# A change to a kernel

A Trainium2 kernel in Tile. Each change is traced through the code before it is run; then its result is given, and at the end why.

## The inputs

From the reference program:

~~~python
D_MODEL = 1024
BATCH = 1
SEQ = 512
DEPTH = 2
GRID_W = 64
CTX_LEN = 256
N_EVEN = (DEPTH + 1) // 2
N_ODD = DEPTH // 2
HEAD_DIM = 64
ATT_HEADS = D_MODEL // (2 * HEAD_DIM)
KV_HEADS = ATT_HEADS // 4
Q_DIM = ATT_HEADS * HEAD_DIM
KV_DIM = KV_HEADS * HEAD_DIM
ATT_COLS = Q_DIM + 2 * KV_DIM
WINDOW = 128
BLOCK = 128
SPAN = BLOCK + 2 * WINDOW
AXIS_DIM = HEAD_DIM // 2
ROPE_BASE = 10000.0
RWKV_N = 64
RWKV_HEADS = D_MODEL // (2 * RWKV_N)
RWKV_DIM = RWKV_HEADS * RWKV_N
DECAY_LORA = 64
ICLR_LORA = 64
GATE_LORA = 128
RWKV_COLS = 3 * RWKV_DIM + DECAY_LORA + ICLR_LORA + GATE_LORA
RWKV_SPLITS = [RWKV_DIM, 2 * RWKV_DIM, 3 * RWKV_DIM,
               3 * RWKV_DIM + DECAY_LORA, 3 * RWKV_DIM + DECAY_LORA + ICLR_LORA]
IN_COLS = ATT_COLS + RWKV_COLS
FOURIER_GROUPS = 4
D_FF = 4 * D_MODEL
N_MOD = 6
NORM_EPS = 1e-6
GN_EPS = 64e-5
NEG_INF = -1e30
kernel_name = "hybrid_swa_rwkv7_fnet_dit"
_drawn_inputs = setup_inputs
def setup_inputs(seed: int = 0) -> dict:
    key = jax.random.key(seed)
    ks = iter(jax.random.split(key, 40))
    nrm = lambda shape, s: jax.random.normal(next(ks), shape, jnp.float32) * s
    uni = lambda shape: jax.random.uniform(next(ks), shape, jnp.float32, 0.0, 0.6)
    D = D_MODEL
    return {
        "x": nrm((BATCH, SEQ, D), 1.0),
        "c": nrm((BATCH, D), 1.0),
        "ctx": nrm((BATCH, CTX_LEN, D), 1.0),
        "c_ctx": nrm((D,), 1.0),
        "ada_w": nrm((DEPTH, D, N_MOD * D), 0.5 * D ** -0.5),
        "ada_b": nrm((DEPTH, N_MOD * D), 0.01),
        "norm1_g": 1.0 + nrm((DEPTH, D), 0.02),
        "norm2_g": 1.0 + nrm((DEPTH, D), 0.02),
        "mix_w_in": nrm((N_EVEN, D, IN_COLS), D ** -0.5),
        "mix_w_out": nrm((N_EVEN, Q_DIM + RWKV_DIM, D), (Q_DIM + RWKV_DIM) ** -0.5),
        "attn_sink": nrm((N_EVEN, ATT_HEADS), 0.5),
        "shift_mu_prev": uni((N_EVEN, RWKV_COLS)),
        "shift_mu_next": uni((N_EVEN, RWKV_COLS)),
        "decay_w0": nrm((N_EVEN, 2, RWKV_DIM), 0.5),
        "decay_w2": nrm((N_EVEN, 2, DECAY_LORA, RWKV_DIM), 0.1),
        "iclr_a0": nrm((N_EVEN, 2, RWKV_DIM), 0.5),
        "iclr_a2": nrm((N_EVEN, 2, ICLR_LORA, RWKV_DIM), 0.1),
        "gate_g2": nrm((N_EVEN, GATE_LORA, RWKV_DIM), GATE_LORA ** -0.5),
        "key_kk": 0.85 + nrm((N_EVEN, RWKV_DIM), 0.05),
        "key_ka": 1.0 + nrm((N_EVEN, RWKV_DIM), 0.05),
        "bonus_rk": nrm((N_EVEN, RWKV_HEADS, RWKV_N), 0.1),
        "lnx_g": 1.0 + nrm((N_EVEN, RWKV_DIM), 0.02),
        "lnx_b": nrm((N_EVEN, RWKV_DIM), 0.01),
        "fourier_w_out": nrm((N_ODD, D, D), D ** -0.5),
        "mlp_w1": nrm((DEPTH, D, D_FF), D ** -0.5),
        "mlp_w2": nrm((DEPTH, D_FF, D), D_FF ** -0.5),
        "final_g": 1.0 + nrm((D,), 0.02),
    }
def setup_inputs(seed=0):
    import zlib
    import numpy as np
    out = dict(_drawn_inputs(seed))
    spreads = {}
    factors = {'ctx': 3.378,
     'norm1_g': 8.0,
     'norm2_g': 18.454,
     'attn_sink': 8.0,
     'decay_w2': 4.517,
     'key_kk': 200.0,
     'key_ka': 55.536,
     'lnx_g': 200.0,
     'lnx_b': 200.0,
     'final_g': 21.271,
     'decay_w0': 7.11,
     'iclr_a0': 6.245,
     'fourier_w_out': 4.443}
    for name, (base, spread) in spreads.items():
        noise = np.random.default_rng([zlib.crc32(name.encode()), seed]).standard_normal(out[name].shape)
        drawn = base * np.exp(spread * noise) if base else spread * noise
        out[name] = __import__('jax').numpy.asarray(drawn.astype(out[name].dtype))
    for name, factor in factors.items():
        out[name] = (out[name] * factor).astype(out[name].dtype)
    return out
~~~

## The kernel

This version passes the check below. Parts that the changes do not touch are left out, as marked.

~~~python
import numpy as np
import concourse.bass as bass
import concourse.tile as tile
from concourse import mybir
F32 = mybir.dt.float32
F32R = mybir.dt.float32r
AF = mybir.ActivationFunctionType
ALU = mybir.AluOpType
AX = mybir.AxisListType
PSUM = bass.MemoryType.PSUM
DRAM = bass.MemoryType.DRAM
D, T, C = 1024, 512, 256
SGB, STB = 10, 5
TC = T + C
# ... lines 15 to 81 left out
    for pp in range(128):
# ... lines 83 to 103 left out
def host(inp):
# ... lines 105 to 128 left out
    put("a0", col(f["iclr_a0"][0].reshape(-1)))
    put("kkk", col(f["key_kk"][0]))
    put("kka", col(f["key_ka"][0]))
    put("rk", col(f["bonus_rk"][0].reshape(-1)))
# ... lines 133 to 135 left out
    put("cc", np.concatenate([col(f["c"][0]), col(f["c_ctx"])], 1))
# ... lines 137 to 141 left out
    a0, a1 = f["ada_w"][0], f["ada_w"][1]
    r["adaA"] = np.stack([a0[:, o : o + 512].reshape(4, 2, 128, 512).transpose(0, 2, 1, 3).reshape(4, 128, 1024) for o in (0, 1024)])
    colT = lambda w, o: w[:, o : o + 128].T
    r["adaM"] = np.concatenate([a0[:, o : o + 256].reshape(2, 4, 128, 256).transpose(0, 2, 1, 3).reshape(2, 128, 1024) for o in (512, 1536)])
    r["adaT"] = np.stack([colT(a0, o + 128 * i) for i in range(2) for o in (768, 1792)])
    r["crow"] = np.concatenate([f["c"][0], f["c_ctx"]])[None]
    r["adaB"] = np.stack([colT(a0, 2048 + 128 * i) for i in range(32)] + [colT(a1, 128 * i) for i in range(48)])
    win = f["mix_w_in"][0]
    tiles = [win[:, rw + o : rw + o + 128] for o in order]
# ... lines 151 to 154 left out
    rows = [np.concatenate([wo[64 * j : 64 * j + 64], wo[256 + 64 * j : 320 + 64 * j]]) for j in range(4)]
    wo2 = np.concatenate(rows + [wo[512:]])
# ... lines 157 to 171 left out
def body(tc, I, out, dbg=None):
    nc = tc.nc
    from contextlib import ExitStack
    es = ExitStack()
    act, dve, pool, pe = nc.scalar, nc.vector, nc.gpsimd, nc.tensor
    const = es.enter_context(tc.tile_pool(name="const", bufs=1))
# ... lines 178 to 186 stand in the diff
    cst = const.tile([128, NC1], F32, name="cst")
    nc.scalar.dma_start(cst, I["cst"][:, :NC1])
    def K(name):
        a, b = _CST[name]
        return cst[:, a:b]
    ident = K("ident")
    ones1 = K("ones")
    identr = const.tile([128, 128], F32R, name="identr")
    act.copy(identr, ident)
    mSr = const.tile([128, 384], F32R, name="mSr")
    ngt = wp.tile([128, 384], F32, tag="st", bufs=STB, name="ngt")
    nc.scalar.dma_start(ngt, I["cst"][:, _CST["mS"][0] : _CST["mS"][1]])
# ... lines 199 to 208 left out
    dve.tensor_scalar(hb, vec[:, _VEC["w0"][0] : _VEC["a0"][1]], 0.5, None, ALU.mult)
# ... lines 210 to 218 left out
    act.activation(sg_, V(vec, "cc"), AF.Tanh, scale=0.5)
    dve.tensor_scalar(sg_, sg_, 0.5, 0.5, ALU.mult, ALU.add)
    for w in range(2):
        dve.tensor_tensor(sT[:, :, w], sg_[:, 8 * w : 8 * w + 8], V(vec, "cc", 8 * w, 8), ALU.mult)
    sB = const.tile([128, 1024], F32, name="sB")
    dmae = [nc.sync, nc.scalar]
    def hq(name):
        return h2("op", F32R, name=name)
    def loadh(ap):
        st = wp.tile([128, 512], F32, tag="st", bufs=STB, name="st")
        nc.sync.dma_start(st, ap)
        return st
    def split_w(parts, op=False):
        r = []
        for st in parts:
# ... lines 234 to 242 left out
    def load(ap):
        return [loadh(ap[:, 512 * o : 512 * o + 512]) for o in range(2)]
    def mm3(o, w, k, x, first, last):
        sl = slice(128 * (k % 4), 128 * (k % 4) + 128)
        whi, wlo = w[k // 4][0][:, sl], w[k // 4][1][:, sl]
        pe.matmul(o, whi, x[0], start=first, stop=False)
        pe.matmul(o, whi, x[1], start=False, stop=False)
        pe.matmul(o, wlo, x[0], start=False, stop=last)
    NI = {}
    def after(key):
        return tc.issue_after(NI[key].ins) if key else ExitStack()
    def norm_rows(pool_, xs, n, tag, pg="E", pt="E", eng=None, bcast=True):
        if isinstance(xs, dict):
            acc = [xs.pop("a"), xs.pop("q")]
        else:
            acc = None
            for k in range(8):
                sq = h2(pt, shape=(128, n), name="sq")
                act.activation(sq, xs[k], AF.Square)
                if acc is None:
                    acc = sq
                else:
                    a2 = h2(pt, shape=(128, n), name="sqa")
# ... lines 266 to 270 left out
        for i in range(nt):
            for j, a in enumerate(acc):
                NI["p1"] = pe.matmul(p1[:, i : i + 1], a[:, 128 * i : 128 * i + 128], ones1, start=j == 0, stop=j == len(acc) - 1)
# ... lines 274 to 276 left out
        pool.tensor_tensor(rs[:, :nt], ms[:, :nt], pw.to_broadcast([128, nt]), ALU.pow)
# ... lines 278 to 280 left out
        for i in range(nt):
            NI["p2"] = pe.matmul(p2[:, 128 * i : 128 * i + 128], rs[:, i : i + 1].to_broadcast([128, 128]), ident, start=True, stop=True)
        rb = h2(pg, shape=(128, n), name="rb")
        act.copy(rb, p2[:, :n])
        return rb
    def mod_split(pool_, x, rb, a, b, hi, lo, n, pg="E"):
        t = h2(pg, shape=(128, n), name="ht")
        dve.scalar_tensor_tensor(t, x, a, rb, ALU.mult, ALU.mult)
# ... lines 289 to 299 stand in the diff
    def ada_bg(upto):
        while ada_state["i"] < upto:
# ... lines 302 to 308 stand in the diff
                    act.activation(st, st, AF.Identity, accum_out=ad2[:, i, u : u + 1])
                else:
                    dve.tensor_tensor_reduce(st, st, su, 1.0, col if u else V(vec, "adb", i), ALU.mult, ALU.add, col)
            ada_state["i"] += 1
            if i == NPA - 1:
                pool.tensor_tensor(adv[:, :NPA], ad2[:, :, 0], ad2[:, :, 1], ALU.add)
                pool.tensor_tensor(adv[:, :NPA], adv[:, :NPA], V(vec, "adb", 0, NPA), ALU.add)
    p1 = ExitStack()
    H = es.enter_context(tc.tile_pool(name="H", bufs=1, reuse_waits="tile"))
    HB = {"E": 8, "op": 24, "sg": SGB, "ed": 4}
    def h2(tag, dt=F32, shape=(128, 512), name="h2"):
        return H.tile(list(shape), dt, tag=tag, bufs=HB[tag], name=name)
    wpn = [0]
    def wpg(dt=F32, shape=(128, 512), name="wpg"):
        wpn[0] += 1
        return wp.tile(list(shape), dt, tag=("whi", "wlo")[wpn[0] % 2], bufs=3, name=name)
    def sub(t, base, dims):
        a = t[:]
        return bass.AP(tensor=a.tensor, offset=a.offset + base, ap=[a.ap[0]] + dims)
    es0 = ExitStack()
    P0 = es0.enter_context(tc.tile_pool(name="P0", bufs=1, reuse_waits="tile"))
    GRP = 3
    st0, xs, cs_, wg = [], [], [], []
    for g in range(2):
        for i in range(4):
            for k in range(2):
                st = h2("op", name="st0")
                nc.sync.dma_start(st, I["adaA"][g, i][:, 512 * k : 512 * k + 512])
                st0.append(st)
        if g == 0:
            for k in range(8):
                t = h2("sg", name=f"x{k}")
                nc.sync.dma_start(t, I["xT"][k])
                xs.append(t)
    mark("ada0")
    bc = lambda c, n: c.unsqueeze(2).to_broadcast([128, n, 2])
    def arow(w, n, pt, pa, mats):
        for k in range(8):
            pe.matmul(pa[0:2, 0 : 128 * n], sT[:, k, :], mats[k], start=(k == 0), stop=(k == 7))
        row = h2("op", shape=(2, 128 * n), name="row")
        act.copy(row, pa[0:2, 0 : 128 * n])
        for u in range(n):
            pe.transpose(pt[:, w, u, :], row[:, 128 * u : 128 * u + 128], ident[0:2, 0:2])
    def aab(pt, j, n):
        js = slice(j, j + n)
# ... lines 354 to 356 left out
    pt = pst("iv", (128, 2, 4, 2))
    arow(0, 4, pt, pst("ch"), st0[0:8])
    rbx = norm_rows(P0, xs, T, "rk", "op")
    arow(1, 4, pt, pst("ch"), st0[8:16])
    aab(pt, 0, 4)
    for m in range(GRP):
        w = []
        for st in load(I["win"][m]):
            hi = P0.tile([128, 512], F32R, tag="gh", bufs=2 * GRP, name="gh")
            lo = P0.tile([128, 512], F32R, tag="gl", bufs=2 * GRP, name="gl")
# ... lines 367 to 370 left out
    for k in range(8):
        t = P0.tile([128, C], F32, name=f"c{k}")
        nc.sync.dma_start(t, I["cT"][k])
        cs_.append(t)
    adaT = []
    sC = P0.tile([128, 1024], F32, name="sC")
# ... lines 377 to 387 stand in the diff
    hx, hc = [], []
    gl_ = [pst("mm") for m in range(GRP)]
    gc_ = [pst(t) for t in ("rk", "ch", "ch")]
    def gctx(m):
        return gc_[m][:, :C]
    def lat(j):
        hi, lo = h2("op", F32R, name="hhi"), h2("op", F32R, name="hlo")
        mod_split(P0, xs[j], rbx, AB0[:, j, 2:3], AB0[:, j, 0:1], hi, lo, T, "op")
        hx.append((hi, lo))
        for m in range(GRP):
            mm3(gl_[m], wg[m], j, hx[j], j == 0, j == 7)
    hct = []
    def con(j):
        if j % 2 == 0:
            hct.append((h2("E", F32R, (128, 2, C), "hchi"), h2("E", F32R, (128, 2, C), "hclo")))
# ... lines 403 to 405 left out
        act.activation(h, h, AF.Identity, scale=AB0[:, j, 3:4], bias=AB0[:, j, 1:2])
# ... lines 407 to 409 left out
        for m in range(GRP):
            mm3(gctx(m), wg[m], j, hc[j], j == 0, j == 7)
    sums = P0.tile([128, 4, 4], F32, name="sums")
    def asum(i, w, eng):
        o = sums[:, i // 2, 2 * (i % 2) + w : 2 * (i % 2) + w + 1]
        if eng is dve:
            jd = P0.tile([128, 1024], F32, tag="jd", bufs=1, name="jd")
            dve.tensor_tensor_reduce(jd, adaT[4 + i], (sB, sC)[w], 1.0, 0.0, ALU.mult, ALU.add, o)
        else:
            jk = P0.tile([128, 1024], F32, tag="jk", bufs=2, name="jk")
            pool.tensor_tensor(jk, adaT[4 + i], (sB, sC)[w], ALU.mult)
            act.activation(jk, jk, AF.Identity, accum_out=o)
# ... lines 422 to 426 left out
    for j in range(4):
        lat(j)
    pt = pst("iv", (128, 2, 2, 2))
    for w in range(2):
        arow(w, 2, pt, pst("rk"), [adaT[2 * w + k // 4][:, 256 * (k % 4) : 256 * (k % 4) + 256] for k in range(8)])
    aab(pt, 4, 2)
    rbc = norm_rows(P0, cs_, C, "rk", "op", eng=pool)
    for j in range(4):
        con(j)
    for j in (4, 5):
        lat(j)
# ... lines 438 to 445 left out
    for j in (6, 7):
        lat(j)
# ... lines 448 to 453 left out
    P = p1.enter_context(tc.tile_pool(name="P", bufs=1, reuse_waits="tile"))
    def z3(name="z3", dt=F32, shape=(128, TC)):
        return P.tile(list(shape), dt, tag="z3", bufs=5, name=name)
    def p4(shape, name="p4", dt=F32):
        return P.tile(list(shape), dt, tag="p4", bufs=2, name=name)
    def cpg(name, shape=(128, 512)):
        return P.tile(list(shape), F32, tag="cp", bufs=7, name=name)
    def inproj(m, ctx=True):
        if m < GRP:
            return gl_[m], gctx(m)
        mark(f'proj{m}')
# ... lines 465 to 471 stand in the diff
            for k in range(8):
                mm3(pc[:, :C], w, k, hc[k], k == 0, k == 7)
        return pl, pc
    def shifted(m, z, pl, pc=None):
# ... lines 476 to 482 stand in the diff
    SPL = {}
    def spill(kind, hp, z, w0=0):
        if kind not in SPL:
            SPL[kind] = dr.tile([6, 128, 4, 128], F32, name=f"spl_{kind}")
        nc.sync.dma_start(SPL[kind][w0:, :, hp, :].rearrange("w p t -> p w t"), z.rearrange("p (w t) -> p w t", t=128))
    def page(kind, w, alloc):
        t = alloc(shape=(128, 4, 128), name="pg" + kind)
        nc.sync.dma_start(t, SPL[kind][w])
        return t
    def key(hp, pl, pc):
        mark(f"key{hp}")
        k = shifted(1 + hp, z3("k"), pl, pc)
        spill("k", hp, k)
        kr = z3("kr")
        act.activation(kr, k, AF.Copy, scale=V(vec, "kkk", hp))
        sq = z3("sq")
        act.activation(sq, kr, AF.Square)
        pn = pst("iv")
        for i in range(6):
            pe.matmul(pn[:, 2 * i : 2 * i + 2], sq[:, 128 * i : 128 * i + 128], K("hind"), start=True, stop=True)
        ns = P.tile([128, 12], F32, tag="ns", bufs=2, name="ns")
        dve.tensor_scalar(ns, pn[:, 0:12], 1e-12, None, ALU.add)
# ... lines 505 to 511 stand in the diff
                    pe.matmul(pb[64 * hh : 64 * hh + 64, 128 * i : 128 * i + 128], nr[:, q + hh : q + hh + 1].to_broadcast([128, 64]), ident, start=True, stop=True)
            dve.tensor_tensor(kr[:, off : off + n], kr[:, off : off + n], pb[:, :n], ALU.mult)
        spill("kk", hp, kr)
    X1 = [h2("sg", F32R, (128, 2, C), "X1c"), h2("sg", F32R, name="X1l0"), h2("sg", F32R, name="X1l1")]
    X2 = [h2("sg", F32R, (128, C), "X2c"), h2("sg", F32R, name="X2l")]
    x1 = lambda a, lat: X1[1 + a][:] if lat else X1[0][:, a, :]
    def lowrank(pl, pc):
        mark("lowrank")
        zl = shifted(0, z3("zl"), pl, pc)
        act.activation(zl[0:64, :], zl[0:64, :], AF.Tanh)
        for lat, o, n in ((0, 0, C), (1, C, T)):
            z = zl[:, o : o + n]
            act.copy(x1(0, lat)[0:64], z[0:64])
            act.copy(x1(0, lat)[64:128], z[0:64])
            act.copy(x1(1, lat)[64:128], z[64:128])
            act.copy(x1(1, lat)[0:64], z[64:128])
            dve.tensor_tensor(X2[lat][0:64], z[0:64], x1(0, lat)[0:64], ALU.subtract)
            dve.tensor_tensor(X2[lat][64:128], z[64:128], x1(1, lat)[64:128], ALU.subtract)
    def lora(hp):
        mark(f"lora{hp}")
        L_ = h2("sg", F32R, (128, 2, 256), f"LW{hp}")
        st = wp.tile([128, 2, 256], F32, tag="st", bufs=STB, name="lwst")
        nc.sync.dma_start(st, I["lw"][hp])
        hi = wp.tile([128, 2, 256], F32R, tag="whi", bufs=3, name="lwhi")
        act.copy(hi, st)
        for a, (h_, l_) in enumerate(((0, 64), (64, 0))):
            act.copy(L_[h_ : h_ + 64, a, :], st[h_ : h_ + 64, a, :])
            dve.tensor_tensor(L_[l_ : l_ + 64, a, :], st[l_ : l_ + 64, a, :], hi[l_ : l_ + 64, a, :], ALU.subtract)
        for a in range(2):
            r = slice(0, 64) if a == 0 else slice(64, 128)
            for d in range(2):
# ... lines 543 to 551 stand in the diff
                spill(f"th{a}{d}", hp, th)
    HW = ((0, 1), (1, 0), (2, 5), (3, 4), (4, 3), (5, 2))
    def c64(t):
        return t.rearrange("p h (c t) -> p (h c) t", t=64)
    class Ops:
        pass
    def sgp(**kw):
        return h2("sg", **kw)
    def prep(i):
        mark(f"prep{i}")
        o = Ops()
        o.GQ, o.PR, o.wc = [[], []], [[], []], []
        lat = i >= 2
        for d in range(2):
            w = HW[i][d]
            th, kk = page(f"th0{d}", w, sgp), page("kk", w, sgp)
            L = sgp(shape=(128, 4, 128), name="L")
            r = page("r", w, sgp) if lat else None
            ta, k = page(f"th1{d}", w, sgp), page("k", w, sgp)
# ... lines 571 to 576 left out
            act.activation(W, L, AF.Exp, scale=-KAPPA)
            iW = L
            act.activation(iW, L, AF.Exp, scale=KAPPA)
            wc = P.tile([128, 4, 2], F32, tag="wc", bufs=6, name="wc")
# ... lines 581 to 583 left out
            for c in range(2):
                cs = slice(64 * c, 64 * c + 64)
                if lat:
                    p_ = h2("op", shape=(128, 4, 128), name="pr")
                else:
                    if c == 0:
                        p2 = h2("ed", shape=(128, 2, 4, 64), name="pr")
# ... lines 591 to 598 left out
                if lat:
                    pool.tensor_tensor(p_[:, :, 64:128], r[:, :, cs], W3, ALU.mult)
                o.PR[d].append(p_)
# ... lines 602 to 607 left out
            for c in range(2):
                cs = slice(64 * c, 64 * c + 64)
                gq = h2("op", shape=(128, 4, 128), name="gq")
# ... lines 611 to 613 left out
        o.wcs = P.tile([128, 2, 2, 4], F32, tag="wcs", bufs=3, name="wcs")
        for d in range(2):
            src = o.wc[d].rearrange("p h c -> p c h")
            pool.tensor_copy(o.wcs[:, :, d, :], src if d == 0 else src[:, ::-1, :])
        return o
    def chunkmats(i, o):
        mark(f"EB{i}")
        lat = i >= 2
        wd = 128 if lat else 64
        o.AB = [P.tile([128, 2, 4, 2, 64], F32, tag="ab", bufs=6, name="ab") for d in range(2)]
        o.ED, o.NAT = [{}, {}], [{}, {}]
        for j in range(2):
            for d in range(2):
                c = j if d == 0 else 1 - j
                if lat:
                    ed = h2("sg", shape=(128, 4, 2, 64), name="ed")
                for hh in range(2):
                    rows = slice(64 * hh, 64 * hh + 64)
                    p = pst("rk", (128, 4, 128))
                    for hp in range(4):
                        pe.matmul(p[:, hp, :wd], o.GQ[d][c][rows, hp, :], o.PR[d][c][rows, hp, :wd], start=True, stop=True)
                    mk = K("mAB")[:, 64 * d : 64 * d + 64].unsqueeze(1).to_broadcast([128, 4, 64])
                    dve.tensor_tensor(o.AB[d][:, c, :, hh, :], p[:, :, 0:64], mk, ALU.mult)
                    if lat:
                        mk = K("mED")[:, 64 * d : 64 * d + 64].unsqueeze(1).to_broadcast([128, 4, 64])
                        dve.tensor_tensor(ed[:, :, hh, :], p[:, :, 64:128], mk, ALU.mult)
                if lat:
                    nc.sync.dma_start(edd[i - 2, d, c], ed)
    edd = dr.tile([4, 2, 2, 128, 4, 2, 64], F32, name="edd")
    def load_ed(i, o):
        for j in range(2):
            for d in range(2):
                c = j if d == 0 else 1 - j
                o.ED[d][c] = h2("ed", shape=(128, 4, 2, 64), name="edl")
                nc.sync.dma_start(o.ED[d][c], edd[i - 2, d, c])
    def naturals(i, o):
        mark(f"nat{i}")
        for j in range(2):
            for d in range(2):
# ... lines 653 to 656 left out
                for hp in range(4):
                    act.activation(gq[:, hp, :], gq[:, hp, :], AF.Copy, scale=o.wc[d][:, hp, c : c + 1])
                nat = gq.rearrange("p h t -> p (h t)")
                p = pst("rk")
                for hp in range(4):
# ... lines 662 to 675 stand in the diff
            qo = 64 if d == 0 else 0
            for b in range(2):
                nc.sync.dma_start(Dg[d, b].rearrange("p (i t) -> i p t", t=32), ABf[d][qo + 32 * b : qo + 32 * b + 32, :, 32 * b : 32 * b + 32])
            Df = Dg[d].rearrange("b p e -> (b p) e")
            for u in range(2):
                if d:
                    nc.sync.dma_start(Mt[rows(u, d), :], Df)
                else:
                    nc.sync.dma_start(M[rows(u, d), :], Df[:, 0:512])
            if d == 0:
                nc.sync.dma_start(Mt[rows(1, 0), 0:496], Df[:, 528:1024])
        def part(t, r, o, dims):
            a = t[r, o : o + 1]
            return bass.AP(tensor=a.tensor, offset=a.offset, ap=[a.ap[0]] + dims)
        by_row, by_col = [[32, 16], [1, 16]], [[1, 16], [32, 16]]
        for u in range(2):
            r = rows(u, 1)
            act.copy(part(M, r, 0, by_row), part(Mt, r, 528 * u, by_col))
# ... lines 694 to 706 stand in the diff
                    dve.tensor_tensor(sub(tt, m * m * m * w, [[m * m, m], [m, m], [1, m]]), sub(a[0], a[1] + s * w, [[32, m], [0, m], [1, m]]),
                                      sub(b[0], b[1] + sb_ * w, [[0, m], [1, m], [rb_, m]]), ALU.mult)
                out_ = sub(pp, 0, [[m * m, n], [m, m], [1, m]]) if step == 0 else sub(R, m, [[s, n], [32, m], [1, m]])
# ... lines 710 to 729 stand in the diff
        act.copy(R3[0:64, 0:16, 24:32], oh[64:128])
        RT = tt
        act.copy(RT[0:64].rearrange("p (i t) -> p i t", t=32), R[0:64].rearrange("p (i t) -> p t i", t=32))
        D2 = dr.tile([2, 2, 16, 32, 32], F32, tag="D2", bufs=2, name="D2")
        D3 = dr.tile([2, 16, 32, 32], F32, tag="D3", bufs=2, name="D3")
        nc.sync.dma_start(D2[0].rearrange("b p i t -> (b p) (i t)"), R[0:32, :])
        nc.sync.dma_start(D3[1].rearrange("p i t -> p (i t)"), R[48:64, :])
        nc.sync.dma_start(D2[1].rearrange("b p i t -> (b p) (i t)"), RT[32:64, :])
        nc.sync.dma_start(D3[0].rearrange("p i t -> p (i t)"), RT[0:16, :])
        Xs = Fm = P.tile([128, 16, 32], F32, tag="Xs", bufs=1, name="Xs")
# ... lines 740 to 745 left out
        p = pst("iv", (128, 16, 32))
# ... lines 747 to 750 left out
        dve.tensor_copy(Fm[0:32], p[0:32])
        p = pst("iv", (128, 16, 32))
        for s in range(16):
            pe.matmul(p[64:96, s, :], Fm[96:128, s, :], ABf[0][96:128, s, 32:64], start=True, stop=True)
            pe.matmul(p[32:64, s, :], Fm[0:32, s, :], ABf[1][0:32, s, 0:32], start=True, stop=True)
# ... lines 756 to 792 stand in the diff
                for d in range(2):
                    pe.matmul(pu[Qr[d], hp, hh, :], o.AB[d][Qr[d], cc[d], hp, hh, :], zs[Qr[d], hp, hh, :], start=True, stop=True)
        puf = pu.rearrange("p a b t -> p (a b t)")
        act.activation(vu[0][Qr[0], :], puf[Qr[0], :], AF.Copy, scale=-1.0)
        dve.tensor_scalar(vu[1][Qr[1], :], puf[Qr[1], :], -1.0, None, ALU.mult)
        Sn = None
        if not last:
            Sn = Sbd[SS["i"] % 2]
            SS["i"] += 1
            psn = pst("ch", (128, 2, 4, 64))
            for hp in range(4):
                for d in range(2):
                    for hh in range(2):
# ... lines 806 to 829 stand in the diff
            for d in range(2):
                w = HW[i][d]
                if w not in y:
                    y[w] = h2("E", shape=(128, 4, 128), name="y")
                ysl = y[w][:, :, 64 * cc[d] : 64 * cc[d] + 64]
                if i >= 4:
                    dve.tensor_tensor(ysl, ysl, py[:, d], ALU.add)
# ... lines 837 to 845 stand in the diff
    def stp(shape=(128, 512), name="st"):
        return wp.tile(list(shape), F32, tag="st", bufs=STB, name=name)
    csn = []
    def rope(zq, writes):
        p = pst("mm")
        pe.matmul(p, K("perm"), zq, start=True, stop=True)
        t = z3("rt", shape=(128, T))
# ... lines 853 to 858 left out
    def rope_tables():
        csn.extend((stp(name="cos"), stp(name="sin")))
        nc.sync.dma_start(csn[0], I["cst"][:, _CST["cos"][0] : _CST["cos"][1]])
        nc.sync.dma_start(csn[1], I["cst"][:, _CST["sin"][0] : _CST["sin"][1]])
    def attk(pl, pc):
        mark("attk")
        kz, kc, kl = h2("sg", name="kz"), h2("sg", shape=(128, C), name="kc"), h2("sg", name="kl")
        act.copy(kz, pl)
        act.copy(kc, pc[:, :C])
        rope(kz, [(kl, slice(0, T))])
        kfz.append(((kc, 0, C), (kl, C, T)))
    def attv(pl, pc):
        mark("attv")
        vc, vl = h2("sg", shape=(128, C), name="vc"), h2("sg", name="vl")
        act.copy(vc, pc[:, :C])
        act.copy(vl, pl)
        for kv in range(2):
            a, b = (0, 64) if kv == 0 else (64, 0)
            kst, k2 = z3("kst", F32R), z3("k2", F32R)
            for kf, o, n in kfz[0]:
                sl = slice(o, o + n)
# ... lines 880 to 887 left out
        vn = z3("Vn", shape=(128, 6, 128))
        for g in range(2):
            p = pst("mm", (128, 4, 128))
            n = 4 if g == 0 else 2
            for u in range(n):
                q = 4 * g + u
                vz = vc[:, 128 * q : 128 * q + 128] if q < 2 else vl[:, 128 * q - C : 128 * q - C + 128]
                pe.transpose(p[:, u, :], vz, ident)
            act.copy(vn[:, 4 * g : 4 * g + n, :], p[:, :n, :])
        Vn.append(vn)
    qd = dr.tile([4, 128, 4, 128], F32, name="qd")
# ... lines 899 to 909 left out
        act.activation(zg, zg, AF.Tanh, scale=0.5)
# ... lines 911 to 914 left out
    at = {}
# ... lines 916 to 948 left out
                scr = wp.tile([128, 512], F32, tag="st", bufs=STB, name="scr")
# ... lines 950 to 957 left out
        act.activation(esk, esk, AF.Exp, scale=0.125)
# ... lines 959 to 969 left out
        at[b] = (Qst, Q2, esk)
    def attn2(b):
# ... lines 972 to 1004 left out
        pb = pst("mm")
# ... lines 1006 to 1018 left out
        for hp in range(4):
            dve.scalar_tensor_tensor(r[:, hp, :], r[:, hp, :], V(vec, "rk", hp), k[:, hp, :], ALU.mult, ALU.mult)
# ... lines 1021 to 1029 left out
    def outhalf(m, half, ins):
        w = split_w([loadh(I["wout"][m][:, 512 * half : 512 * half + 512])])
        p = pst("mm")
        for k in range(4):
            mm3(p, w, k, ins[k], k == 0, k == 3)
# ... lines 1035 to 1037 left out
    def outA(ms):
# ... lines 1039 to 1041 left out
        for m in ms:
            xo = h2("sg", name="xo")
            nc.sync.dma_start(xo, I["xT"][m])
# ... lines 1045 to 1049 left out
    def read(w):
        mark("read")
        if not rws:
            rws.extend((hq("rwhi"), hq("rwlo")) for hp in range(4))
            g2.append(cpg("g2"))
            nc.sync.dma_start(g2[0], I["g2"])
        zg = cpg("zg", (128, 128))
        nc.sync.dma_start(zg, zgd[w - 2])
        bon = cpg("bon", (128, 4, 128))
        nc.sync.dma_start(bon, bond[w - 2])
        pcn = pst("rk", (128, 4, 128))
# ... lines 1061 to 1063 left out
        y2 = cpg("y2", (128, 4, 128))
        act.activation(y2, pcn, AF.Square)
        pvv = pst("ch")
        for hp in range(4):
            pe.matmul(pvv[:, 2 * hp : 2 * hp + 2], y2[:, hp, :], K("hind"), start=True, stop=True)
        vs = P.tile([128, 8], F32, tag="vs", bufs=2, name="vs")
        dve.tensor_scalar(vs, pvv[:, 0:8], 1.0 / 64, 64e-5, ALU.mult, ALU.add)
        vr = P.tile([128, 8], F32, tag="vr", bufs=2, name="vr")
        pool.tensor_tensor(vr, vs, pw.to_broadcast([128, 8]), ALU.pow)
        pbv = pst("rk", (128, 4, 128))
        for hp in range(4):
            for hh in range(2):
                pe.matmul(pbv[64 * hh : 64 * hh + 64, hp, :], vr[:, 2 * hp + hh : 2 * hp + hh + 1].to_broadcast([128, 64]), ident, start=True, stop=True)
        p = pst("ch", (128, 4, 128))
        for hp in range(4):
            pe.matmul(p[:, hp, :], g2[0][:, 128 * hp : 128 * hp + 128], zg, start=True, stop=True)
        for hp in range(4):
            dve.scalar_tensor_tensor(yc[:, hp, :], yc[:, hp, :], V(vec, "lng", hp), pbv[:, hp, :], ALU.mult, ALU.mult)
            dve.scalar_tensor_tensor(yc[:, hp, :], yc[:, hp, :], V(vec, "lnb", hp), bon[:, hp, :], ALU.add, ALU.add)
        dve.tensor_tensor(yc, yc, p, ALU.mult)
        sl = slice(128 * (w - 2), 128 * (w - 1))
        for hp in range(4):
# ... lines 1086 to 1096 stand in the diff
    O = {}
    PC, PI, PS = 0, 0, 0
    def pri(n):
        return tc.high_priority(offset=n) if n else ExitStack()
    def stage(i):
        with pri(PS):
            O[i] = prep(i)
            chunkmats(i, O[i])
            naturals(i, O[i])
    def invert(i):
        with pri(PI):
            inverse(i, O[i])
# ... lines 1109 to 1120 stand in the diff
        while late:
            late.pop(0)()
    def qtile(j):
        tile_(16 + j, lambda pl, pc: qproj(j, pl), ctx=False)
    fill = {
# ... lines 1126 to 1132 left out
    late.append(lambda: stage(1))
    rope_tables()
    late.append(lambda: invert(1))
    for j in range(4):
        qtile(j)
    tile_(13, lambda pl, pc: gproj(pl), ctx=False)
    tile_(14, attk)
    tile_(15, attv)
    flush()
# ... lines 1142 to 1153 stand in the diff
        for f in fill[i]:
            f()
        del O[i]
        ada_bg(14 + 2 * i)
    for w in (2, 5):
        read(w)
    ada_bg(24)
# ... lines 1161 to 1166 stand in the diff
    SQ = {}
    SQP = []
    def squares(x, k):
        sq = SQP[0].tile([128, 512], F32, tag="sqa" if k == 0 else "sq", bufs=1 if k == 0 else 2, name="sq") if SQP else h2("E", name="sq")
        act.activation(sq, x, AF.Square)
# ... lines 1172 to 1177 left out
    def scaled(x, ai, k):
        a = AM[:, ai, k : k + 1]
        hi, lo = hq("uhi"), hq("ulo")
        act.activation(hi, x, AF.Copy, scale=a)
# ... lines 1182 to 1195 left out
    def xt(name):
        return h2("sg", name=name)
    def zq(name, dt=F32R, shape=(128, 512)):
        return Q.tile(list(shape), dt, tag="zq", bufs=34, name=name)
    def tq(name, shape=(128, 512)):
        return h2("E", shape=shape, name=name)
# ... lines 1202 to 1208 left out
    def mlp(l, xs, ai, sh, gt, nxt):
# ... lines 1210 to 1212 left out
        rb = norm_rows(Q, SQ, T, "rk")
        gs = []
        for f in range(NG):
            st = load(I["w1"][l, f])
            pr = [tq("wb") for u in range(2)]
            for u in range(2):
                b = adv[:, sh + 4 * u : sh + 4 * u + 4].unsqueeze(2).to_broadcast([128, 4, 128])
# ... lines 1220 to 1228 left out
            pb = pst("rk")
# ... lines 1230 to 1239 left out
        for half in range(2):
            zs = []
# ... lines 1242 to 1311 left out
        st = load(I["fw"][m])
# ... lines 1313 to 1318 left out
        for st in fou["w", m]:
# ... lines 1320 to 1333 left out
    AB = {}
    for gp in range(2):
        for t in range(4):
            p = pst(("mm", "mm", "mm", "ch", "ch", "iv", "mm", "mm")[4 * gp + t], (128, 2, 256))
            with after("p1" if 4 * gp + t >= IB else None):
                for gi in range(2):
                    g = 2 * gp + gi
                    for k in range(2):
                        hi, lo = hs[2 * g + k]
                        sl = slice(128 * t, 128 * t + 128)
                        ch, cl = cshi[:, 256 * k : 256 * k + 256], cslo[:, 256 * k : 256 * k + 256]
# ... lines 1345 to 1361 left out
    for g in range(4):
        pp = pst("mm"), pst("mm")
# ... lines 1364 to 1396 left out
        fst = wp.tile([4, 512], F32, tag="st", bufs=STB, name="fst")
# ... lines 1398 to 1402 left out
    for m in range(8):
# ... lines 1404 to 1407 left out
        pq, pp = pst("mm"), pst("mm")
# ... lines 1409 to 1434 left out
        act.activation(y, x, AF.Copy, scale=V(vec, "fg", m))
# ... lines 1436 to 1481 left out
def kernel(**inputs):
# ... lines 1483 to 1486 left out
    I = {k: nc.dram_tensor(k + "_in", a.shape, F32, kind="ExternalInput").ap() for k, a in arrays.items()}
# ... lines 1488 to 1493 left out
~~~

## The check

Each version is built for the chip and then run in the instruction-level simulator with its race detector on. The run must end, and the outputs must be finite and agree with the reference within bounds. A version can fail by a data race, a semaphore race, a deadlock, NaN or inf, wrong values, a read of memory that it has not written, or a refusal by the build. The simulator fills memory that was never written with NaN and refuses most reads of bytes that still belong to an earlier tile. Tile gives a tile its slot at its first write; tiles of one tag take their slots in the order in which the code first writes them, while other ready work may be reordered; a deadlock over slots is found when the kernel is built. The race detector takes semaphore waits and drains, with what follows from them, as order. Queue order serves between TensorE's matmuls and transposes, except in the row-tile case below; on another engine it does not order a compute instruction's write after an earlier compute instruction's read, whatever the distance. It also counts as data races, when nothing orders them, two engines on one PSUM bank and 32-partition quadrant, reads included; two matmuls from different row tiles of one tiling mode into one bank and quadrant; and two Pool instructions in which different Q7 cores both read or both write the same 16 partitions, the cores being counted from each operand's start partition. A wait on an engine's compute instruction covers its earlier compute instructions. Most reads of SBUF or PSUM bytes last written under another tensor's name are refused, padding included.

## Change 1, to the kernel above

~~~diff
--- before.py
+++ after.py
@@ -178,9 +178,15 @@
     wp = es.enter_context(tc.tile_pool(name="wp", bufs=1))
     ps = es.enter_context(tc.tile_pool(name="ps", bufs=1, space=PSUM))
     dr = es.enter_context(tc.tile_pool(name="dr", bufs=1, space=DRAM))
+    WARM = {}
+    PH = [""]
     PSB = {"mm": 3, "rk": 2, "ch": 2, "iv": 1}
     def pst(tag, shape=(128, 512), name="ps"):
-        return ps.tile(list(shape), F32, tag=tag, bufs=PSB[tag], name=name)
+        p = ps.tile(list(shape), F32, tag=tag, bufs=PSB[tag], name=name)
+        for _ in range(WARM.get((PH[0], tag), 0)):
+            a = p[:]
+            pe.matmul(bass.AP(tensor=a.tensor, offset=a.offset, ap=[a.ap[0], [1, 512]]), identr, identr.unsqueeze(1).to_broadcast([128, 4, 128]), start=True, stop=True)
+        return p
     vec = const.tile([128, NV], F32, name="vec")
     nc.sync.dma_start(vec, I["vec"])
     NC1 = _CST["cos"][0]
@@ -289,11 +295,20 @@
         act.activation(hi, t, AF.Identity, bias=b)
         dve.scalar_tensor_tensor(lo, t, b, hi, ALU.add, ALU.subtract)
     def mark(name):
+        PH[0] = name.rstrip("0123456789") if not name.startswith("attn") else name
         if dbg is not None and "_marks" in dbg:
             dbg["_marks"].append((int(nc.get_next_instruction_name().split("-")[1]), name))
     def dump(name, ap):
         if dbg and name in dbg:
             nc.sync.dma_start(dbg[name], ap)
+    def silu_row(t, w, tmp):
+        nc.sync.dma_start(t, I["crow"][:, 1024 * w : 1024 * w + 1024].to_broadcast([128, 1024]))
+        n = 1024 // len(tmp)
+        for u, sr in enumerate(tmp):
+            tu = t[:, n * u : n * u + n]
+            act.activation(sr, tu, AF.Tanh, scale=0.5)
+            dve.tensor_scalar(sr, sr, 0.5, 0.5, ALU.mult, ALU.add)
+            dve.tensor_tensor(tu, sr, tu, ALU.mult)
     ada_state = {"i": 0}
     NPA = 24
     ad2 = const.tile([128, NPA, 2], F32, name="ad2")
@@ -302,7 +317,11 @@
             i = ada_state["i"]
             col = adv[:, i : i + 1]
             for u in range(2):
-                st = loadh(I["adaB"][i][:, 512 * u : 512 * u + 512])
+                if i < NPA:
+                    st = cpg("ada")
+                    nc.sync.dma_start(st, I["adaB"][i][:, 512 * u : 512 * u + 512])
+                else:
+                    st = loadh(I["adaB"][i][:, 512 * u : 512 * u + 512])
                 su = sB[:, 512 * u : 512 * u + 512]
                 if i < NPA:
                     pool.tensor_tensor(st, st, su, ALU.mult)
@@ -377,11 +396,7 @@
     for i in range(8):
         if i == 4:
             for w, t in ((0, sB), (1, sC)):
-                nc.sync.dma_start(t, I["crow"][:, 1024 * w : 1024 * w + 1024].to_broadcast([128, 1024]))
-                sr = P0.tile([128, 1024], F32, tag="jk", bufs=2, name="sr")
-                act.activation(sr, t, AF.Tanh, scale=0.5)
-                dve.tensor_scalar(sr, sr, 0.5, 0.5, ALU.mult, ALU.add)
-                dve.tensor_tensor(t, sr, t, ALU.mult)
+                silu_row(t, w, [P0.tile([128, 1024], F32, tag="jk", bufs=2, name="sr")])
         st = P0.tile([128, 1024], F32, tag="st0", bufs=6, name="st0")
         nc.sync.dma_start(st, I["adaM"][i] if i < 4 else I["adaT"][i - 4])
         adaT.append(st)
@@ -465,7 +480,8 @@
         w = split_w(load(I["win"][m]))
         pl = pst("mm")
         for k in range(8):
-            mm3(pl, w, k, hx[k], k == 0, k == 7)
+            with after(("lora", m - LT, k) if ("lora", m - LT, k) in NI else None):
+                mm3(pl, w, k, hx[k], k == 0, k == 7)
         pc = None
         if ctx:
             pc = pst("ch" if m < 14 else "mm")
@@ -476,7 +492,7 @@
         ctx = pc is not None
         mp, mn, mc = V(vec, "mup", m), V(vec, "mun", m), mcf[:, m : m + 1]
         for p, off, n in (((pc, 0, C),) if ctx else ()) + ((pl, C if ctx else 0, T),):
-            act.activation(z[:, off : off + n], p[:, :n], AF.Identity, scale=mc)
+            NI["sh"] = act.activation(z[:, off : off + n], p[:, :n], AF.Identity, scale=mc)
             dve.scalar_tensor_tensor(z[:, off + 1 : off + n], p[:, : n - 1], mp, z[:, off + 1 : off + n], ALU.mult, ALU.add)
             dve.scalar_tensor_tensor(z[:, off : off + n - 1], p[:, 1:n], mn, z[:, off : off + n - 1], ALU.mult, ALU.add)
         return z
@@ -505,7 +521,7 @@
         nr = P.tile([128, 12], F32, tag="nr", bufs=2, name="nr")
         pool.tensor_tensor(nr, ns, pw.to_broadcast([128, 12]), ALU.pow)
         for off, n in ((0, C), (C, T)):
-            pb = pst("rk")
+            pb = pst(KPB)
             for i in range(n // 128):
                 q = (off // 128 + i) * 2
                 for hh in range(2):
@@ -543,9 +559,9 @@
                 cols = slice(128 * d, 128 * d + 128)
                 th = p4((128, TC), "th")
                 for lat, o, n in ((0, 0, C), (1, C, T)):
-                    p = pst("ch")
+                    p = pst("rk")
                     pe.matmul(p[:, :n], L_[:, a, cols], x1(a, lat), start=True, stop=False)
-                    pe.matmul(p[:, :n], L_[r, a, cols], X2[lat][r], start=False, stop=True)
+                    NI["lora", hp, 4 * a + 2 * d + lat] = pe.matmul(p[:, :n], L_[r, a, cols], X2[lat][r], start=False, stop=True)
                     act.activation(th[:, o : o + n], p[:, :n], AF.Tanh, scale=0.5, bias=hb[:, 8 * a + 4 * d + hp : 8 * a + 4 * d + hp + 1])
                 if a == 0:
                     dve.tensor_scalar(th, th, 0.5, 0.5, ALU.mult, ALU.add)
@@ -662,14 +678,19 @@
                     pe.transpose(p[:, 128 * hp : 128 * hp + 128], gq[:, hp, :], ident)
                 act.copy(nat, p)
                 o.NAT[d][c] = nat
+    I2 = ()
     Rt = P.tile([128, 1024], F32, name="Rt")
     pool.memset(Rt, 0.0)
     pool.memset(sub(Rt, 0, [[33, 32]]), 1.0)
     def inverse(i, o):
         mark(f"inv{i}")
         ABf = [o.AB[d].rearrange("p c h e t -> p (c h e) t") for d in range(2)]
-        Mp, tt = p4((128, 1024), "Minv"), p4((128, 1024), "Mt")
-        M, Mt = Mp[:, 0:512], tt
+        if i in I2:
+            M, Mb, tt = h2("E", name="Minv"), h2("E", name="Mb"), sB
+        else:
+            Mp, tt = p4((128, 1024), "Minv"), p4((128, 1024), "Mt")
+            M, Mb = Mp[:, 0:512], Mp[:, 512:1024]
+        Mt = tt
         Dg = dr.tile([2, 2, 16, 1024], F32, tag="Dg", bufs=2, name="Dg")
         rows = lambda u, d: slice(64 * u + 32 * d, 64 * u + 32 * d + 32)
         for d in (1, 0):
@@ -694,13 +715,13 @@
             act.copy(part(M, r, 16, by_row), part(Mt, r, 512, by_col))
         act.copy(part(M, rows(1, 0), 0, by_row), part(Mt, rows(1, 0), 0, by_row))
         R = Rt
-        dve.tensor_scalar(sub(R, 1, [[66, 8]]), sub(Mp, 1, [[66, 8]]), -1.0, None, ALU.mult)
+        dve.tensor_scalar(sub(R, 1, [[66, 8]]), sub(M, 1, [[66, 8]]), -1.0, None, ALU.mult)
         pp = P.tile([128, 128], F32, tag="pp", bufs=1, name="pp")
         for m in (2, 4, 8):
             n, s = 8 // m, 66 * m
             for step in range(2):
                 if step == 0:
-                    a, b, sb_, rb_ = (Mp, m), (R, 33 * m), s, 32
+                    a, b, sb_, rb_ = (M, m), (R, 33 * m), s, 32
                 else:
                     a, b, sb_, rb_ = (R, 0), (pp, 0), m * m, m
                 for w in range(n):
@@ -710,20 +731,20 @@
                 dve.tensor_reduce(out_, sub(tt, 0, [[m * m * m, n], [m * m, m], [m, m], [1, m]]), AX.X, ALU.add, negate=step == 0)
         lo_, up = slice(0, 64), slice(64, 128)
         Rl = R[:, 0:512].rearrange("p (i t) -> p i t", t=32)
-        Yh = Mp[:, 768:896].rearrange("p (i t) -> p i t", t=8)
-        Yb = Mp[:, 512:768].rearrange("p (i t) -> p i t", t=16)
-        oh = Mp[:, 896:1024].rearrange("p (i t) -> p i t", t=8)
+        Yh = Mb[:, 256:384].rearrange("p (i t) -> p i t", t=8)
+        Yb = Mb[:, 0:256].rearrange("p (i t) -> p i t", t=16)
+        oh = Mb[:, 384:512].rearrange("p (i t) -> p i t", t=8)
         act.copy(Yh[lo_], Rl[up, :, 0:8])
         act.copy(Yh[up], Rl[up, :, 8:16])
         act.copy(Yb[lo_], Rl[lo_, :, 0:16])
         act.copy(Yb[up], Rl[lo_, :, 0:16])
         act.copy(R[lo_, 512:1024].rearrange("p (i t) -> p i t", t=32)[:, :, 16:32], Rl[up, :, 0:16])
         for step in range(2):
-            a0, a1, b = (16, 32, 768) if step == 0 else (512, 16, None)
+            ma, a0, a1 = (M, 16, 32) if step == 0 else (Mb, 0, 16)
             for r0 in (0, 8):
-                dve.tensor_tensor(sub(tt, 0, [[128, 8], [16, 8], [1, 16]]), sub(Mp, a0 + a1 * r0, [[a1, 8], [0, 8], [1, 16]]),
-                                  sub(Mp, b, [[0, 8], [1, 8], [8, 16]]) if step == 0 else sub(pp, 0, [[0, 8], [1, 8], [8, 16]]), ALU.mult)
-                dve.tensor_reduce(sub(pp, 8 * r0, [[8, 8], [1, 8]]) if step == 0 else sub(Mp, 896 + 8 * r0, [[8, 8], [1, 8]]),
+                dve.tensor_tensor(sub(tt, 0, [[128, 8], [16, 8], [1, 16]]), sub(ma, a0 + a1 * r0, [[a1, 8], [0, 8], [1, 16]]),
+                                  sub(Mb, 256, [[0, 8], [1, 8], [8, 16]]) if step == 0 else sub(pp, 0, [[0, 8], [1, 8], [8, 16]]), ALU.mult)
+                dve.tensor_reduce(sub(pp, 8 * r0, [[8, 8], [1, 8]]) if step == 0 else sub(Mb, 384 + 8 * r0, [[8, 8], [1, 8]]),
                                   sub(tt, 0, [[128, 8], [16, 8], [1, 16]]), AX.X, ALU.add, negate=step == 0)
         R3 = R.rearrange("p (i t) -> p i t", t=32)
         dve.tensor_copy(R3[0:64, 0:16, 16:24], oh[0:64])
@@ -756,37 +777,32 @@
         act.activation(ABf[0][64:96, :, 32:64], p[64:96], AF.Copy, scale=-1.0)
         dve.tensor_scalar(ABf[1][32:64, :, 0:32], p[32:64], -1.0, None, ALU.mult)
     SS = {"S": None, "i": 0}
-    Sbd = [P.tile([128, 2, 4, 128], F32, name=f"Sbd{i}") for i in range(2)]
-    for t in Sbd:
-        pool.memset(t, 0.0)
+    Sbd = [P.tile([128, 2, 4, 64], F32, name=f"Sbd{i}") for i in range(2)]
     y = {}
-    def chain_step(i, j, o, vp):
+    def chain_step(i, j, o):
         mark(f"chain{i}")
         cc = (j, 1 - j)
         last = i == 5 and j == 1
         S = SS["S"]
         Gr = (slice(0, 64), slice(64, 128))
         Qr = (slice(64, 128), slice(0, 64))
-        pv = pst("ch")
-        for d in range(2):
-            for hp in range(4):
-                pe.matmul(pv[Gr[d], 128 * hp : 128 * hp + 128], vp[d][:, hp, 64 * cc[d] : 64 * cc[d] + 64], ident, start=True, stop=True)
         vu = [cpg("vu") for d in range(2)]
         for d in range(2):
             pool.memset(vu[d][Qr[d], :], 0.0)
-            act.copy(vu[d][Gr[d], :], pv[Gr[d], :])
+            nc.sync.dma_start(vu[d][Gr[d], :], vtd[HW[i][d], 64 * cc[d] : 64 * cc[d] + 64, :])
         hcol = lambda hp, hh: slice(128 * hp + 64 * hh, 128 * hp + 64 * hh + 64)
-        pz = pst("ch", (128, 4, 2, 64))
+        pz = [pst("ch", (128, 4, 64)) for hh in range(2)]
         for hp in range(4):
-            if S is not None:
+            for hh in range(2):
+                rows = slice(64 * hh, 64 * hh + 64)
+                if S is not None:
+                    for d in range(2):
+                        pe.matmul(pz[hh][Qr[d], hp, :], o.PR[d][cc[d]][rows, hp, 0:64], S[rows, d, hp, :], start=True, stop=False)
                 for d in range(2):
-                    pe.matmul(pz[Qr[d], hp], o.PR[d][cc[d]][:, hp, 0:64], S[:, d, hp], start=True, stop=False)
-            for hh in range(2):
-                for d in range(2):
-                    pe.matmul(pz[Qr[d], hp, hh, :], o.AB[d][:, cc[d], hp, hh, :], vu[d][:, hcol(hp, hh)], start=S is None, stop=S is None or hh == 1)
+                    pe.matmul(pz[hh][Qr[d], hp, :], o.AB[d][:, cc[d], hp, hh, :], vu[d][:, hcol(hp, hh)], start=S is None, stop=True)
         zs = cpg("zs", (128, 4, 2, 64))
-        act.copy(zs[:, 0:2], pz[:, 0:2])
-        dve.tensor_copy(zs[:, 2:4], pz[:, 2:4])
+        act.copy(zs[:, :, 0, :], pz[0])
+        dve.tensor_copy(zs[:, :, 1, :], pz[1])
         pu = pst("ch", (128, 4, 2, 64))
         for hp in range(4):
             for hh in range(2):
@@ -806,24 +822,19 @@
                         rows = slice(64 * hh, 64 * hh + 64)
                         pe.matmul(psn[rows, d, hp, :], o.NAT[d][cc[d]][:, hcol(hp, hh)], vu[d][:, hcol(hp, hh)], start=True, stop=True)
             f8 = lambda t: t.rearrange("p d h t -> p (d h) t")
-            if S is not None:
+            if S is None:
+                act.copy(f8(Sn), f8(psn))
+            else:
                 tm = P.tile([128, 8, 64], F32, tag="tm", bufs=1, name="tm")
-                for hh in range(2):
-                    rows = slice(64 * hh, 64 * hh + 64)
-                    pool.tensor_tensor(tm[rows], f8(S)[rows, :, rows], o.wcs[rows, j].rearrange("p d h -> p (d h)").unsqueeze(2).to_broadcast([64, 8, 64]), ALU.mult)
-            for hh in range(2):
-                rows = slice(64 * hh, 64 * hh + 64)
-                if S is None:
-                    act.copy(f8(Sn)[rows, :, rows], f8(psn)[rows])
-                else:
-                    dve.tensor_tensor(f8(Sn)[rows, :, rows], f8(psn)[rows], tm[rows], ALU.add)
+                pool.tensor_tensor(tm, f8(S), o.wcs[:, j].rearrange("p d h -> p (d h)").unsqueeze(2).to_broadcast([128, 8, 64]), ALU.mult)
+                dve.tensor_tensor(f8(Sn), f8(psn), tm, ALU.add)
         if i >= 2:
             py = pst("ch", (128, 2, 4, 64))
             for hp in range(4):
                 for d in range(2):
                     for hh in range(2):
                         rows = slice(64 * hh, 64 * hh + 64)
-                        pe.matmul(py[rows, d, hp, :], S[:, d, hp, rows], o.PR[d][cc[d]][:, hp, 64:128], start=True, stop=False)
+                        pe.matmul(py[rows, d, hp, :], S[rows, d, hp, :], o.PR[d][cc[d]][rows, hp, 64:128], start=True, stop=False)
                     for hh in range(2):
                         rows = slice(64 * hh, 64 * hh + 64)
                         pe.matmul(py[rows, d, hp, :], vu[d][:, hcol(hp, hh)], o.ED[d][cc[d]][:, hp, hh, :], start=False, stop=True)
@@ -837,9 +848,18 @@
                 else:
                     act.copy(ysl, py[:, d])
         SS["S"] = Sn
+    vtd = dr.tile([6, 128, 512], F32, name="vtd")
     def vproj(hp, pl, pc):
         mark(f"vproj{hp}")
-        spill("v", hp, shifted(5 + hp, z3("v"), pl, pc))
+        v = shifted(5 + hp, z3("v"), pl, pc)
+        spill("v", hp, v)
+        vt = z3("vt", shape=(128, 6, 128))
+        for u0, n in ((0, 4), (4, 2)):
+            p = pst(VPS[u0 // 4], (128, 4, 128))
+            for u in range(n):
+                pe.transpose(p[:, u, :], v[:, 128 * (u0 + u) : 128 * (u0 + u) + 128], ident)
+            act.copy(vt[:, u0 : u0 + n, :], p[:, :n, :])
+        nc.sync.dma_start(vtd[:, :, 128 * hp : 128 * hp + 128].rearrange("w t c -> t w c"), vt)
     def rproj(hp, pl):
         mark("rproj")
         spill("r", hp, shifted(9 + hp, z3("r", shape=(128, T)), pl), 2)
@@ -1086,11 +1106,17 @@
             act.copy(rws[hp][0][:, sl], yc[:, hp, :])
             dve.tensor_tensor(rws[hp][1][:, sl], yc[:, hp, :], rws[hp][0][:, sl], ALU.subtract)
     late = []
-    ADM = range(9, 20)
+    LT = 3
+    S0 = 1
+    KPB = "iv"
+    VPS = "iv", "iv"
+    ADM = {m: 2 for m in [7,8,9,10,11,12,16,17,18,19,13,14]}
     def tile_(m, post, ctx=True):
+        if 0 <= m - LT < 4:
+            lora(m - LT)
         pr = inproj(m, ctx)
-        if m > 4:
-            ada_bg(min(ada_state["i"] + (2 if m in ADM else 1), 24))
+        with after("sh" if "sh" in NI else None):
+            ada_bg(min(ada_state["i"] + ADM.get(m, 0), 24))
         while late:
             late.pop(0)()
         late.append(lambda: post(*pr))
@@ -1109,12 +1135,11 @@
     tile_(0, lowrank)
     for hp in range(4):
         tile_(1 + hp, lambda pl, pc, hp=hp: key(hp, pl, pc))
-        late.append(lambda hp=hp: lora(hp))
-    tile_(5, lambda pl, pc: vproj(0, pl, pc))
-    late.append(lambda: stage(0))
-    late.append(lambda: invert(0))
-    for hp in range(1, 4):
+    for hp in range(4):
         tile_(5 + hp, lambda pl, pc, hp=hp: vproj(hp, pl, pc))
+        if hp == S0:
+            late.append(lambda: stage(0))
+            late.append(lambda: invert(0))
     for hp in range(4):
         tile_(9 + hp, lambda pl, pc, hp=hp: rproj(hp, pl), ctx=False)
     def flush():
@@ -1142,12 +1167,11 @@
     stage(2)
     invert(2)
     for i in range(6):
-        vp = [page("v", w, cpg) for w in HW[i]]
         if i >= 2:
             load_ed(i, O[i])
         for j in range(2):
             with pri(PC):
-                chain_step(i, j, O[i], vp)
+                chain_step(i, j, O[i])
         if i < 3:
             stage(i + 3)
             invert(i + 3)
@@ -1161,6 +1185,7 @@
     for j in range(4):
         dump(f"att{j}", att[j])
     mark("outproj")
+    silu_row(sB, 0, [h2("op", name="sr") for u in range(2)])
     def later_A(i, sc, g):
         dve.scalar_tensor_tensor(AM[:, i, :], adv[:, sc : sc + 8], 1.0, V(vec, g), ALU.add, ALU.mult)
     US = []
~~~

### Trace

1. Hunks in order.
 - `pst`: optional warm matmuls, driven by `WARM` (empty) and `PH`.
 - `mark` sets `PH[0]`. New `silu_row`.
 - `ada_bg`: for `i < NPA` the staging tile moves from `wp` tag "st" to `P` tag "cp" (7 slots).
 - P0 block: sB/sC are built through `silu_row`.
 - `inproj`: each k is issued after a lora matmul. `shifted` records `NI["sh"]`.
 - `key`: pb moves from "rk" to "iv". `lora`: p moves from "ch" to "rk", and its matmul is recorded.
 - `inverse`: Mp is split into M and Mb.
 - `Sbd` shrinks to [128,2,4,64] and loses its memsets. `chain_step`: vu comes by DMA from vtd, pz becomes two banks, S is compact. `vproj` transposes and writes vtd.
 - `tile_` order: lora at m-3, stage(0) after vproj(1), ADM a dict. The `vp` pages go. `silu_row(sB, 0, ...)` runs at outproj.

2. Warm matmuls. `WARM.get((PH[0], tag), 0)` is 0 for every key, so the loop body with `identr` never runs. `PH` is bound before the first `mark`. Closed.

3. `silu_row`. In P0, len(tmp)=1, n=1024, and sr is a [128,1024] tile. The operations and their order match the removed lines. At outproj, len=2, n=512, and sr is [128,512] from "op". u=0 covers t[:,0:512] and u=1 covers 512:1024. The DMA rewrites sB with row w=0, the same value as before, and `I2 = ()` means sB was never used as scratch. Is there a slot for two "op" tiles? rws holds 8 of 24. The other holders are partly in lines left out, but each sr dies after its DVE multiply. Nothing printed fills the tag.

4. `ada_bg` counts. ADM lists 12 tiles at 2 each: 24 columns. First call is tile_(7): 0→2. Tile 12 reaches 12, and tiles 16..19, 13 and 14 reach 24. The `i == NPA - 1` block runs once. The later `ada_bg(14+2*i)` and `ada_bg(24)` do nothing. cpg and pool P exist before tile_(0). Each st is written by DMA, multiplied by Pool, summed by ACT and freed. The edge from "sh" goes to ACT instructions only and starts at an instruction of an earlier post, which needs no "cp" slot. No cycle.

5. Lora order. tile_(1) pops lowrank, tile_(2) key(0), tile_(3) calls lora(0) first. Are X1/X2 written by then? Yes, by lowrank in tile_(1). lora(1..3) run at tiles 4, 5, 6. Keys `4*a+2*d+lat` span 0..7, so k=0..7 all exist for m=3..6. At m=7, key ("lora",4,k) is absent, giving an empty stack. The edges run from older PE instructions to newer ones. The lora matmuls need an "rk" slot (freed by the th activation), a p4 slot (freed by the spill), L_ and whi. None of these waits for inproj(m) of the same tile, which is traced later.

6. PSUM slots around tile 3. gl_ fills "mm" 3/3. gl_[0] and gl_[1] are freed by lowrank and key(0), so inproj(3) takes a free one while gl_[2] waits for key(1). "ch" holds gc_[1] and gc_[2]; gc_[1] is freed by key(0), so pc fits. "rk" held gc_[0], freed by lowrank before lora(0). "iv" has one buffer: pn is read into ns by DVE, then pb is written (n=256), read, and written again (n=512). Each is read before the next first write, and no two must live together. vproj's two p tiles are the same. No slot deadlock.

7. stage(0) now runs in tile_(7)'s pop, after vproj(1). It pages k, kk, th0d and th1d. key(3) was popped in tile_(5) and lora(3) traced in tile_(6), so all four hp columns are spilled. inverse(0) needs both p4 slots, and those th tiles are freed by their spills.

8. vtd contents. v is [128 channels, 768]. Transposing block q gives [t, c] in p[:,u,:]. Groups u0=0,n=4 and u0=4,n=2 fill vt[:,0:6]. The DMA puts vt[t,w,c] at vtd[w,t,128hp+c]. For the first chain step, i=0, j=0, d=1: HW=1, cc=1, rows 64:128 of window 1, all 512 columns. The removed matmul gave vp[...,64:128] transposed at 128hp: the same numbers. The last step, i=5, j=1, d=0: w=5, rows 64:128. vproj(3) is traced before the chain, and Tile tracks the DRAM tile, so the read waits for four writers. The Trainium skill says a dependent DMA needs the completion semaphore; Tile emits it. z3 has 5 slots; v and vt are both transient, before the attv tiles.

9. vu. Memset on Qr[d] and DMA on Gr[d] are disjoint partitions and together cover 128 rows before the AB matmuls read `vu[d][:, ...]`. A slot last used by an ada tile was released by ACT after Pool's write, so the start-64 memset is ordered behind it.

10. pz arithmetic. Formerly PR(128 rows) × block-diagonal S gave two 64-column halves. Half hh used only rows 64hh. The new matmul uses `PR[rows, hp, 0:64]` and `S[rows, d, hp, :]`, both starting at 64hh, with output Qr[d]. Equal.

11. Is this a row-tile conflict? hh=0 (row tile 0) writes only pz[0] and hh=1 (row tile 64) only pz[1], which are two banks. The AB matmul that follows has K=128, so it is not another row tile of the 64-row mode, and queue order serves. In py the two row tiles write rows 0:64 and 64:128: one bank, different quadrants, where only one bank and quadrant would count.

12. has_written. The PSUM page of the Trainium skill says that a starting matmul clears bits over the bank × the quadrants written. In pz[0], hp=0: start d0 (64:128), start d1 (0:64), then both accumulate. Only then does hp=1 start. py closes its pair per (hp,d) likewise, and its second start touches the other quadrants. With S None, start=True, stop=True. No open group is cleared.

13. "ch" slots. pz[0] and pz[1] take both, first written in that order. pu waits for pz[0], freed by `act.copy(zs[:, :, 0, :], pz[0])`. psn waits for pz[1], freed by the DVE copy. py waits for pu. The copies depend only on finished pz groups. ACT and DVE read different banks, and zs is fully covered.

14. Compact S without memset. psn is written for both hh, d and all hp, so `act.copy(f8(Sn), f8(psn))` fills all 128×512. Later steps write all of Sn from psn+tm. tm multiplies f8(S) [128,8,64] by wcs[:, j] as (d h), the same factors as per half before. Pool's operands are SBUF and start at 0; DVE has one PSUM input. No unwritten byte is read.

15. inverse indices. 768→Mb 256, 512→Mb 0, 896→Mb 384. M reads reach 16+256+224+15=511. `sub` on a slice keeps `a.offset`, so Mb starts at 512. Same bytes as before.

16. Space: Sbd drops from 4096 to 2048 bytes each, and nothing else grows in SBUF. Late names (LT, KPB, VPS, vtd) are bound before the first call.

17. Weighing: no fault was found. The riskiest new access is the 64-row S matmul into pz, closed by `pz = [pst("ch", (128, 4, 64)) for hh in range(2)]`. Residual doubt lies in the left-out "op" and "cp" holders. The forecast is that it passes.

Verdict before the run: it passes the check (chance of passing: 82 in 100).

### Result

The version passed the check.

## Why change 1 passed

A near version failed with a data race:

~~~text
PsumBankConflict: PSUM bank conflict (core 0): PE WRITE(ps_3259) and the earlier PE WRITE(ps_3259) both use PSUM bank 2, partitions 64-95, and nothing orders them: the earlier instruction is PE instruction #1256 and engine PE is only synchronized with PE instructions through #1251. PSUM collision: two Tensor Engine matmuls from different row tiles (stationary operands at SBUF partitions 0 and 64, tiling mode 64x64) write the same PSUM bank quadrant (partitions 64-127 and 64-127) without ordering. The PE array runs different row tiles of one tiling mode concurrently; on trn2 this is NRT error 1004 (PSUM_COLLISION) at 4 or more fp32 columns per matmul and silently wrong sums at 1-2 columns.
[cut]
~~~

From that version to this one:

~~~diff
--- before.py
+++ after.py
@@ -792,17 +792,16 @@
             nc.sync.dma_start(vu[d][Gr[d], :], vtd[HW[i][d], 64 * cc[d] : 64 * cc[d] + 64, :])
         hcol = lambda hp, hh: slice(128 * hp + 64 * hh, 128 * hp + 64 * hh + 64)
-        pz = pst("ch", (128, 4, 2, 64))
+        pz = [pst("ch", (128, 4, 64)) for hh in range(2)]
         for hp in range(4):
-            if S is not None:
-                for hh in range(2):
+            for hh in range(2):
+                rows = slice(64 * hh, 64 * hh + 64)
+                if S is not None:
                     for d in range(2):
-                        rows = slice(64 * hh, 64 * hh + 64)
-                        pe.matmul(pz[Qr[d], hp, hh, :], o.PR[d][cc[d]][rows, hp, 0:64], S[rows, d, hp, :], start=True, stop=False)
-            for hh in range(2):
+                        pe.matmul(pz[hh][Qr[d], hp, :], o.PR[d][cc[d]][rows, hp, 0:64], S[rows, d, hp, :], start=True, stop=False)
                 for d in range(2):
-                    pe.matmul(pz[Qr[d], hp, hh, :], o.AB[d][:, cc[d], hp, hh, :], vu[d][:, hcol(hp, hh)], start=S is None, stop=True)
+                    pe.matmul(pz[hh][Qr[d], hp, :], o.AB[d][:, cc[d], hp, hh, :], vu[d][:, hcol(hp, hh)], start=S is None, stop=True)
         zs = cpg("zs", (128, 4, 2, 64))
-        act.copy(zs[:, 0:2], pz[:, 0:2])
-        dve.tensor_copy(zs[:, 2:4], pz[:, 2:4])
+        act.copy(zs[:, :, 0, :], pz[0])
+        dve.tensor_copy(zs[:, :, 1, :], pz[1])
         pu = pst("ch", (128, 4, 2, 64))
         for hp in range(4):
~~~

The easiest place to break was the split of the state product into 64-row halves. With the compact `Sbd`, `o.PR[d][cc[d]][rows, hp, 0:64]` starts at partition 0 for `hh` 0 and 64 for `hh` 1, while both write rows `Qr[d]`. The line `pz = [pst("ch", (128, 4, 64)) for hh in range(2)]` gives each row tile its own bank.

The near version had one `pz` of shape (128, 4, 2, 64). Its message names matmuls with stationary operands at partitions 0 and 64, mode 64x64, both writing partitions 64-127 of bank 2. The pair is likely `hh` 0 and `hh` 1 at `d` = 0, since `Qr[0]` is 64:128. The rule comes from the message and the PSUM page: queue order does not cover different row tiles of one tiling mode in one bank and quadrant.

The removed code used a full 128-row product, so it had no row tiles there. In `py` the two halves write different quadrants, so one bank is enough.

The split guards a second thing (not run). In the near order the `hh` 1 starts cleared the `has_written` bits of the open `hh` 0 columns in the same bank and quadrants. By the PSUM page, the later `start=False` AB product would then overwrite the state term. Now each bank closes both `d` groups of one `hp` before the next start.

On a chip. No chip run of this version is shown, and a pass in the simulator leaves that open.

The trace in hindsight. The forecast was right. Step 11 decided it, and step 12 added the accumulation order within each bank.

Two steps have false words. Step 4: "First call is tile_(7): 0→2". `ada_bg` is called from tile 0 with `upto` 0; tile 7 is the first call that advances it. The total of 12 × 2 = 24 stands. Step 13: "py waits for pu". In the last chain step no `psn` is made, so the "ch" order is `pz[0]`, `pz[1]`, `pu`, `py`, and `py` takes whichever slot of `pz[0]` and `pz[1]` `pu` did not take, freed by its copy. No deadlock follows.

Step 3 rested on left-out holders of "op"; the pass settles that, and likewise the "cp" doubt of step 17.

To carry over. When a 128-row matmul is split into 64-row halves that write the same output partitions, check that each row tile has its own PSUM bank or that a wait or an explicit drain orders the two, and that no start falls in a bank and quadrant while another group there is open.
